# A change to a kernel

A Trainium2 kernel in Tile for eight cores. Each change is traced through the code before it is run; then its result is given, and at the end why.

## The reference

~~~python
import jax, jax.numpy as jnp
from jax import lax
import numpy as np
D_MODEL = 4096
BATCH = 1
SEQ = 256
DEPTH = 1
D_MIX = D_MODEL
HEAD_DIM = 128
W_A = 3 * D_MIX // 8
W_B = 5 * D_MIX // 16
W_C = D_MIX - W_A - W_B
H_A = W_A // HEAD_DIM
H_B = W_B // HEAD_DIM
CONV_WIDTH = 31
CHUNK = 128
POOL_WINDOWS = (2, 4, 8, 16)
N_POOL_GROUPS = len(POOL_WINDOWS)
C_GROUP = W_C // N_POOL_GROUPS
EPS = 1e-6
COL_WIDTHS = (W_A, W_A, W_A, W_B, W_B, W_B, W_C, W_C)
P_IN = 3 * W_A + 3 * W_B + 2 * W_C
SPLITS = (W_A, 2 * W_A, 3 * W_A, 3 * W_A + W_B, 3 * W_A + 2 * W_B, 3 * W_A + 3 * W_B, 3 * W_A + 3 * W_B + W_C)
kernel_name = "hybrid_conv_gmlp_pool_parallel_heads"
def _rmsnorm(x, g):
    xf = x.astype(jnp.float32)
    r = lax.rsqrt(jnp.mean(xf * xf, axis=-1, keepdims=True) + EPS)
    return (xf * r * g.astype(jnp.float32)).astype(x.dtype)
def _layernorm(x, g, b):
    xf = x.astype(jnp.float32)
    mu = jnp.mean(xf, axis=-1, keepdims=True)
    var = jnp.mean(jnp.square(xf - mu), axis=-1, keepdims=True)
    y = (xf - mu) * lax.rsqrt(var + EPS) * g.astype(jnp.float32) + b.astype(jnp.float32)
    return y.astype(x.dtype)
def _conformer_conv_branch(a_val, a_glu, conv_w, conv_b, ln_g, ln_b, pw):
    h = a_val * jax.nn.sigmoid(a_glu)
    h = lax.conv_general_dilated(
        h, conv_w[:, None, :].astype(h.dtype), window_strides=(1,),
        padding=[(CONV_WIDTH - 1, 0)],
        dimension_numbers=("NWC", "WIO", "NWC"),
        feature_group_count=h.shape[-1]) + conv_b
    h = jax.nn.silu(_layernorm(h, ln_g, ln_b))
    return h @ pw
def _gmlp_chunk_branch(u, v, ln_g, ln_b, ws, bias):
    b, s, c = v.shape
    u = jax.nn.gelu(u)
    v = _layernorm(jax.nn.gelu(v), ln_g, ln_b)
    vc = v.reshape(b, s // CHUNK, CHUNK, H_B, HEAD_DIM)
    ws_causal = jnp.tril(ws)
    sp = jnp.einsum('hpq,bnqhd->bnphd', ws_causal, vc) + bias.T[None, None, :, :, None]
    return u * sp.reshape(b, s, c)
def _pool_branch(c_in, c_w, c_scale):
    b, s, c = c_in.shape
    cf = c_in.astype(jnp.float32)
    cs = jnp.cumsum(cf, axis=1)
    count = jnp.arange(1, s + 1, dtype=jnp.float32)[:, None]
    diffs = []
    for gi, w in enumerate(POOL_WINDOWS):
        sl = slice(gi * C_GROUP, (gi + 1) * C_GROUP)
        csg = cs[..., sl]
        lag = jnp.pad(csg, ((0, 0), (w, 0), (0, 0)))[:, :s]
        mean = (csg - lag) / jnp.minimum(count, float(w))
        diffs.append(mean - cf[..., sl])
    d = jnp.stack(diffs, axis=2).astype(c_in.dtype)
    y = jnp.einsum('bsgc,gcd->bsgd', d, c_w).reshape(b, s, c)
    return y * c_scale
def setup_float32(seed: int = 0) -> dict:
    key = jax.random.key(0)
    ks = jax.random.split(key, 20)
    f32 = jnp.float32
    nrm = lambda k, shape, scale: jax.random.normal(k, shape, f32) * scale
    return {
        "x": nrm(ks[0], (BATCH, SEQ, D_MODEL), 1.0),
        "norm_g": 1.0 + nrm(ks[1], (DEPTH, D_MODEL), 0.02),
        "w_in": nrm(ks[2], (DEPTH, D_MODEL, P_IN), D_MODEL ** -0.5),
        "conv_w": nrm(ks[3], (DEPTH, CONV_WIDTH, W_A), CONV_WIDTH ** -0.5),
        "conv_b": nrm(ks[4], (DEPTH, W_A), 0.02),
        "a_ln_g": 1.0 + nrm(ks[5], (DEPTH, W_A), 0.02),
        "a_ln_b": nrm(ks[6], (DEPTH, W_A), 0.02),
        "a_pw": nrm(ks[7], (DEPTH, W_A, W_A), W_A ** -0.5),
        "b_ln_g": 1.0 + nrm(ks[8], (DEPTH, W_B), 0.02),
        "b_ln_b": nrm(ks[9], (DEPTH, W_B), 0.02),
        "b_ws": nrm(ks[10], (DEPTH, H_B, CHUNK, CHUNK), CHUNK ** -0.5),
        "b_bias": 1.0 + nrm(ks[11], (DEPTH, H_B, CHUNK), 0.02),
        "c_w": nrm(ks[12], (DEPTH, N_POOL_GROUPS, C_GROUP, C_GROUP), C_GROUP ** -0.5),
        "c_scale": 1.0 + nrm(ks[13], (DEPTH, W_C), 0.1),
        "w_out": nrm(ks[14], (DEPTH, D_MIX, D_MODEL), D_MIX ** -0.5),
        "final_g": 1.0 + nrm(ks[15], (D_MODEL,), 0.02),
    }
def reference_float32(x, norm_g, w_in, conv_w, conv_b, a_ln_g, a_ln_b, a_pw, b_ln_g, b_ln_b,
              b_ws, b_bias, c_w, c_scale, w_out, final_g):
    for l in range(DEPTH):
        h = _rmsnorm(x, norm_g[l])
        proj = h @ w_in[l]
        a_val, a_glu, a_gate, b_u, b_v, b_gate, c_in, c_gate = jnp.split(proj, SPLITS, axis=-1)
        ya = _conformer_conv_branch(a_val, a_glu, conv_w[l], conv_b[l], a_ln_g[l], a_ln_b[l], a_pw[l])
        ya = ya * jax.nn.silu(a_gate)
        yb = _gmlp_chunk_branch(b_u, b_v, b_ln_g[l], b_ln_b[l], b_ws[l], b_bias[l])
        yb = yb * jax.nn.silu(b_gate)
        yc = _pool_branch(c_in, c_w[l], c_scale[l])
        yc = yc * jax.nn.silu(c_gate)
        y = jnp.concatenate([ya, yb, yc], axis=-1) @ w_out[l]
        x = x + y
    return _rmsnorm(x, final_g)
_first_inputs = setup_float32
def setup_float32(seed=0):
    import zlib
    import numpy as np
    out = dict(_first_inputs(seed))
    spreads = {}
    factors = {'norm_g': 4.441,
     'conv_b': 33.108,
     'a_ln_g': 64.0,
     'a_ln_b': 64.0,
     'b_ln_g': 44.379,
     'b_ln_b': 40.729,
     'b_bias': 31.315,
     'final_g': 7.997,
     'c_scale': 4.339}
    for name, (base, spread) in spreads.items():
        noise = np.random.default_rng([zlib.crc32(name.encode()), seed]).standard_normal(out[name].shape)
        drawn = base * np.exp(spread * noise) if base else spread * noise
        out[name] = __import__('jax').numpy.asarray(drawn.astype(out[name].dtype))
    for name, factor in factors.items():
        out[name] = (out[name] * factor).astype(out[name].dtype)
    return out
_narrow_inputs = setup_float32
def setup_float32(seed=0):
    out = dict(_narrow_inputs(seed))
    wider = {'a_ln_g': 8.74,
     'a_ln_b': 9.02,
     'b_ln_g': 5.36,
     'b_ln_b': 5.35,
     'b_bias': 5.15,
     'c_scale': 5.21,
     'final_g': 3.18}
    for name, times in wider.items():
        mean = out[name].mean()
        out[name] = (mean + times * (out[name] - mean)).astype(out[name].dtype)
    return out
_drawn_inputs = setup_float32
def setup_float32(seed=0):
    import zlib
    import numpy as np
    out = dict(_drawn_inputs(seed))
    spreads = {}
    factors = {}
    for name, (base, spread) in spreads.items():
        noise = np.random.default_rng([zlib.crc32(name.encode()), seed]).standard_normal(out[name].shape)
        drawn = base * np.exp(spread * noise) if base else spread * noise
        out[name] = __import__('jax').numpy.asarray(drawn.astype(out[name].dtype))
    for name, factor in factors.items():
        out[name] = (out[name] * factor).astype(out[name].dtype)
    return out
def setup_inputs():
    return {k: jnp.asarray(v).astype(jnp.bfloat16) for k, v in setup_float32(0).items()}
def reference(**inputs):
    out = reference_float32(**{k: v.astype(jnp.float32) for k, v in inputs.items()})
    return jax.tree.map(lambda v: v.astype(jnp.bfloat16), out)
~~~

## The kernel

This version passes the check below.

~~~python
import numpy as np
import concourse.bass as bass
from concourse import mybir
from concourse.kernels.custom_comms.operand import DstId, remote_transfer
from concourse.libnrt import PhysicalAddress, get_dma_mask_from_physical, logical_to_physical_core_id
BF = mybir.dt.bfloat16
F32 = mybir.dt.float32
ACTF = mybir.ActivationFunctionType
ALU = mybir.AluOpType
AX = mybir.AxisListType
PE = mybir.EngineType.PE
PAIR = ("core_a", "core_b")
ALL8 = ("core_a", "core_b", "hbm")
EPS = 1e-6
GROUPS = [list(range(8))]
def input_shard_spec():
    return {
        "conv_w": (None, None, ALL8),
        "conv_b": (None, ALL8),
        "a_ln_g": (None, ALL8),
        "a_ln_b": (None, ALL8),
        "a_pw": (None, None, ALL8),
        "b_ln_g": (None, PAIR),
        "b_ln_b": (None, PAIR),
        "c_w": (None, PAIR, None, None),
        "c_scale": (None, PAIR),
        "w_out": (None, None, ALL8),
        "final_g": (ALL8,),
    }
def _pool_matrices():
    out = np.zeros((4, 128, 384), np.float32)
    for g, w in enumerate((2, 4, 8, 16)):
        m = np.zeros((256, 256), np.float32)
        for t in range(256):
            lo = max(0, t - w + 1)
            m[lo : t + 1, t] = 1.0 / min(t + 1, w)
            m[t, t] -= 1.0
        out[g, :, 0:256] = m[0:128, :]
        out[g, :, 256:384] = m[128:256, 128:256]
    return out
def _consts():
    c = np.zeros((128, 512), np.float32)
    c[:, 0:128] = np.eye(128)
    q = np.arange(128)
    c[:, 128:256] = (q[:, None] <= q[None, :])
    c[:, 256:384] = 1.0
    c[0:64, 384] = 1.0
    c[64:128, 385] = 1.0
    return c
def kernel(tc, ins, outs):
    nc = tc.nc
    x = ins["x"][0]
    w_in = ins["w_in"][0]
    w_out = ins["w_out"][0]
    out = outs[0][0]
    import ml_dtypes
    consb_d = nc.inline_tensor(_consts().astype(ml_dtypes.bfloat16), name="cons_bf16")
    pm_d = nc.inline_tensor(_pool_matrices().astype(ml_dtypes.bfloat16), name="pool_mats")
    from contextlib import ExitStack
    with ExitStack() as es:
        cpool = es.enter_context(tc.sbuf_pool(name="const", bufs=1))
        w1p = es.enter_context(tc.sbuf_pool(name="w1", bufs=5))
        xp = es.enter_context(tc.sbuf_pool(name="xin", bufs=4))
        wp = es.enter_context(tc.sbuf_pool(name="work", bufs=1))
        jp = es.enter_context(tc.sbuf_pool(name="junk", bufs=2))
        acc_p = es.enter_context(tc.psum_pool(name="acc", bufs=1))
        tr_p = es.enter_context(tc.psum_pool(name="trp", bufs=4))
        gAa = cpool.tile([128, 256], BF, name="gAa")
        gAb = cpool.tile([64, 256], BF, name="gAb")
        stB = cpool.tile([128, 8, 4], F32, name="stB")
        stA = cpool.tile([128, 8, 4], F32, name="stA")
        hall = cpool.tile([128, 12, 256], BF, name="hall")
        gG = cpool.tile([128, 384], BF, name="gG")
        y1a = cpool.tile([128, 8, 512], BF, name="y1a")
        y1m = cpool.tile([128, 4, 256], BF, name="y1m")
        yAa = cpool.tile([128, 8, 256], BF, name="yAa")
        yAm = cpool.tile([128, 4, 256], BF, name="yAm")
        zall0 = cpool.tile([128, 8, 257], F32, name="zall0")
        zall1 = cpool.tile([128, 8, 257], F32, name="zall1")
        zall = [zall0, zall1]
        shared = [gAa, gAb, stB, stA, hall, gG, y1a, y1m, yAa, yAm, zall0, zall1]
        es.enter_context(tc.manual_schedule())
        cc = es.enter_context(
            tc.collective(replica_groups=GROUPS, shared_outs=[b[:] for b in shared], sems=10)
        )
        def exchange(k, dsts, srcs):
            inc = 0
            for d, s, pat, sz in srcs:
                inc += cc.remote_dma_broadcast_einops(d, s, remote_sem=cc.sems[k], repeat=pat, sizes=sz)
            cc.wait_inc(cc.sems[k], inc, acquire=dsts)
        def swap(k, dsts, make, engines=16):
            n = 0
            for arm in tc.SwitchCoreId([mybir.EngineType.Pool], n=128):
                me = arm.pa.phys
                rank = arm.logical % 2
                to = logical_to_physical_core_id(arm.logical - rank + (rank ^ 1), 0, trn_type="TRN2")
                pa = PhysicalAddress.from_phys(to)
                free = [e for e in range(16) if get_dma_mask_from_physical(me, to) >> e & 1]
                pairs = make(rank)
                each = engines // len(pairs)
                trs = []
                for q, (d, s) in enumerate(pairs):
                    mine = free[q * each : (q + 1) * each]
                    assert len(mine) == each
                    trs.append(
                        remote_transfer(
                            dst_ids=[DstId(rid=pa.rid, pnc=pa.pnc)],
                            dma_engine_mask=sum(1 << e for e in mine),
                            remote_sem=cc.sems[k].sem,
                            src=s,
                            dst=d,
                        )
                    )
                n = each * len(pairs)
                cc.remote_dma_fused(trs)
            cc.wait_inc(cc.sems[k], n, acquire=dsts)
        def to_rank0(k, dst, src, slot):
            for arm in tc.SwitchCoreId([mybir.EngineType.Pool], n=256):
                node4 = arm.node_id_4
                rank = arm.logical % 8
                to = logical_to_physical_core_id(arm.logical - rank, node4, trn_type="TRN2")
                pa = PhysicalAddress.from_phys(to)
                mask = get_dma_mask_from_physical(arm.pa.phys, to)
                mask = sum(1 << e for e in [e for e in range(16) if mask >> e & 1][:8])
                cc.remote_dma_fused(
                    [
                        remote_transfer(
                            dst_ids=[DstId(rid=pa.rid, pnc=pa.pnc)],
                            dma_engine_mask=mask,
                            remote_sem=cc.sems[k].sem,
                            src=src,
                            dst=slot(rank),
                        )
                    ]
                )
                if rank == 0:
                    cc.wait_inc(cc.sems[k], 64, acquire=[dst])
        GATHER = "R p f -> S p R f"
        MIX = "R (p s) f -> S (R p) s f"
        warm = cpool.tile([128, 512], BF, name="warm")
        nc.vector.memset(warm[:], 0.0)
        def acc_pair(name, tag):
            return [acc_p.tile([128, 512], F32, name=f"{name}{t}", tag=f"{tag}{t}") for t in range(2)]
        pw_ = acc_pair("pwarm", "accB")
        for i in range(6):
            nc.tensor.matmul(pw_[0][:], lhsT=warm[:, 0:128], rhs=warm[:], start=True, stop=True)
        xch = []
        def load_x(i):
            xt = xp.tile([128, 2, 512], BF, name="xt")
            nc.sync.dma_start(out=xt[:], in_=x[:, 512 * i : 512 * i + 512].rearrange("(t p) k -> p t k", p=128))
            xch.append(xt)
        load_x(0)
        pid = nc.sync.partition_id()
        par = pid & 1
        pr = pid // 2
        consb = cpool.tile([128, 512], BF, name="consb")
        nc.scalar.dma_start(out=consb[:], in_=consb_d[:, :])
        ident = consb[:, 0:128]
        grow = cpool.tile([32, 128], BF, name="grow")
        nc.scalar.dma_start(out=grow[:], in_=ins["norm_g"][0].rearrange("(k p) -> k p", p=128))
        identf_t = cpool.tile([128, 128], F32, name="identf")
        nc.vector.tensor_copy(identf_t[:], ident)
        identf = identf_t[:]
        nhalf = cpool.tile([128, 2], F32, name="nhalf")
        nc.gpsimd.memset(nhalf[:], -0.5)
        hA = wp.tile([128, 286], F32, name="hA")
        hB = wp.tile([128, 158], BF, name="hB")
        nc.gpsimd.memset(hA[:, 0:30], 0.0)
        nc.gpsimd.memset(hB[0:64, 0:30], 0.0)
        def rpow(o, i):
            nc.gpsimd.tensor_tensor(out=o, in0=i, in1=nhalf[:, 0 : i.shape[1]], op=ALU.pow)
        crow = cpool.tile([34, 192], BF, name="crow")
        nc.gpsimd.dma_start(out=crow[0:31, 0:192], in_=ins["conv_w"][0])
        for r, nm in ((31, "conv_b"), (32, "a_ln_g"), (33, "a_ln_b")):
            nc.gpsimd.dma_start(out=crow[r : r + 1, 0:192], in_=ins[nm][:, :])
        for z_ in zall:
            nc.gpsimd.memset(z_[:], 0.0)
        w1 = []
        off1 = pr * 384 + par * 1536
        for i in range(8):
            if i > 0:
                load_x(i)
            wt = w1p.tile([128, 4, 384], BF, name="wt1", tag="w")
            nc.sync.dma_start(
                out=wt[:], in_=w_in[512 * i : 512 * i + 512, bass.ds(off1, 384)].rearrange("(k p) c -> p k c", p=128)
            )
            w1.append(wt)
        def wcols(i, off, n):
            wt = w1p.tile([128, 4, 384], BF, name="wt2", tag="w")
            nc.sync.dma_start(
                out=wt[:, :, 0:n],
                in_=w_in[512 * i : 512 * i + 512, bass.ds(off, n)].rearrange("(k p) c -> p k c", p=128),
            )
            return wt
        pw = cpool.tile([128, 12, 192], BF, name="pw")
        wo1 = cpool.tile([128, 8, 2, 512], BF, name="wo1")
        wo1m = cpool.tile([128, 4, 512], BF, name="wo1m")
        woA = cpool.tile([128, 8, 512], BF, name="woA")
        woAm = cpool.tile([128, 4, 512], BF, name="woAm")
        def dram(t, off, ap):
            return bass.AP(tensor=t.tensor, offset=t.offset + off, ap=ap)
        YB, YC = 1536, 2816
        a_pw = ins["a_pw"][0]
        late = []
        for r in range(0, 8, 2):
            late.append((woA[:, r : r + 2, :], dram(w_out, 192 * r * 512, [[512, 128], [512 * 192, 2], [1, 512]])))
        wo1_loads = []
        for j in range(2):
            for q, base in ((0, YC), (1, YB)):
                for e in range(2):
                    wo1_loads.append(
                        (
                            wo1[:, 4 * e + q : 4 * e + q + 3 : 2, j, :],
                            dram(w_out, (base + 128 * j + 640 * e) * 512, [[512, 128], [512 * 320, 2], [1, 512]]),
                        )
                    )
        smalls = []
        for r in range(8):
            ra, rb = 192 * r + 64 * (r % 2), 192 * r + 128 * (1 - r % 2)
            smalls.append((pw[16 * r : 16 * r + 16, 0:8, :], dram(a_pw, ra * 192, [[8 * 192, 16], [192, 8], [1, 192]])))
            smalls.append((pw[16 * r : 16 * r + 16, 8:12, :], dram(a_pw, rb * 192, [[4 * 192, 16], [192, 4], [1, 192]])))
        for r in range(8):
            smalls.append(
                (woAm[16 * r : 16 * r + 16, :, :], dram(w_out, (192 * r + 128) * 512, [[2048, 16], [512, 4], [1, 512]]))
            )
        for r in range(8):
            base = (YB if r % 2 else YC) + 320 * (r // 2) + 256
            smalls.append((wo1m[16 * r : 16 * r + 16, :, :], dram(w_out, base * 512, [[2048, 16], [512, 4], [1, 512]])))
        tail_loads = wo1_loads[4:]
        def load(q, n=1):
            for _ in range(min(n, len(q))):
                d, s = q.pop(0)
                nc.sync.dma_start(out=d, in_=s)
        late += wo1_loads[:4]
        w2, w3, w4 = [], [], []
        for i in range(8):
            w2.append(wcols(i, pr * 320 + (8448 - par * (8448 - 5888)), 320))
        for i in range(8):
            w3.append(wcols(i, pr * 384 + 3072 + par * (1536 - pr * 64), 384))
            load(smalls, 2)
            if i % 2 == 1:
                load(late)
        for i in range(8):
            w4.append(wcols(i, pr * 320 + (9728 - par * (9728 - 7168)), 320))
            load(smalls)
            if i % 2 == 1:
                load(late)
        load(smalls, 100)
        def psum_tr(shape, dt=BF):
            return tr_p.tile(shape, dt, name="ptr", tag="tr")
        gcol = cpool.tile([128, 32], F32, name="gcol")
        p0 = psum_tr([128, 32])
        nc.tensor.transpose(p0[:], grow[:], ident[0:32, 0:32])
        nc.vector.tensor_copy(gcol[:], p0[:])
        xT = cpool.tile([128, 32, 256], BF, name="xT")
        ss = wp.tile([128, 2, 8], F32, name="ss")
        acc1 = acc_pair("acc1", "accA")
        M1 = (0, 256, 128)
        def x_transposes(i):
            pt = psum_tr([128, 4, 256])
            for k in range(4):
                for t in range(2):
                    nc.tensor.transpose(
                        pt[:, k, 128 * t : 128 * t + 128], xch[i][:, t, 128 * k : 128 * k + 128], ident
                    )
            for t in range(2):
                jk = jp.tile([128, 512], BF, name="jk", tag="jk")
                nc.scalar.activation(jk[:], xch[i][:, t, :], ACTF.Square, accum_out=ss[:, t, i : i + 1])
            return pt
        pidv = nc.vector.partition_id()
        parv = pidv & 1
        npar = 1 - parv
        even = (pidv // 2) * 2
        partner = even + npar
        ccol = cpool.tile([128, 2, 34], F32, name="ccol")
        diag = cpool.tile([128, 31, 128], BF, name="diag")
        def conv_rows():
            crow2 = cpool.tile([34, 256], BF, name="crow2")
            nc.vector.tensor_copy(crow2[:, 0:128], crow[:, bass.ds(parv * 64, 128)])
            for d in (128, 192):
                nc.vector.tensor_copy(crow2[:, d : d + 64], crow[:, bass.ds(npar * 128, 64)])
            ps = []
            for h in range(2):
                p1 = psum_tr([128, 34])
                nc.tensor.transpose(p1[:], crow2[:, 128 * h : 128 * h + 128], ident[0:34, 0:34])
                ps.append(p1)
            return ps
        def conv_cols(ps):
            for h, p1 in enumerate(ps):
                nc.vector.tensor_scalar(ccol[:, h, 0:31], p1[:, 0:31], 0.5, None, op0=ALU.mult)
                nc.vector.tensor_copy(ccol[:, h, 31:34], p1[:, 31:34])
        def build_diag(lo, hi):
            for k in range(lo, min(hi, 31)):
                nc.scalar.activation(diag[:, k, :], ident, ACTF.Copy, scale=ccol[:, 1, k : k + 1])
        def p1_chunk(i):
            for k in range(4):
                kt = 4 * i + k
                for m in range(3):
                    nc.tensor.matmul(
                        acc1[m // 2][:, 256 * (m % 2) : 256 * (m % 2) + 256],
                        lhsT=w1[i][:, k, M1[m] : M1[m] + 128],
                        rhs=xT[:, kt, :],
                        start=(kt == 0 and m != 1),
                        stop=(kt == 31),
                        skip_group_check=True,
                    )
        pt = x_transposes(0)
        def x_evict(i, pt):
            nc.vector.tensor_tensor(
                out=xT[:, 4 * i : 4 * i + 4, :],
                in0=pt[:],
                in1=gcol[:, 4 * i : 4 * i + 4].unsqueeze(2).to_broadcast([128, 4, 256]),
                op=ALU.mult,
            )
        for i in range(7):
            x_evict(i, pt)
            pt = x_transposes(i + 1)
            if i == 6:
                ssum = wp.tile([128, 2], F32, name="ssum")
                nc.vector.reduce_sum(ssum[:], ss[:], axis=AX.X)
                rcol = cpool.tile([128, 2], F32, name="rcol")
                nc.vector.tensor_scalar(ssum[:], ssum[:], 1.0 / 4096, EPS, op0=ALU.mult, op1=ALU.add)
                rpow(rcol[:], ssum[:])
            if i == 3:
                rows = conv_rows()
            p1_chunk(i)
            if i == 3:
                conv_cols(rows)
            if i >= 4:
                build_diag(2 * (i - 4), 2 * (i - 3))
        prb = psum_tr([128, 256], F32)
        for t in range(2):
            nc.tensor.matmul(
                prb[:, 128 * t : 128 * t + 128],
                lhsT=rcol[:, t : t + 1].to_broadcast([128, 128]),
                rhs=identf,
                start=True,
                stop=True,
            )
        x_evict(7, pt)
        build_diag(6, 31)
        p1_chunk(7)
        rbc = cpool.tile([128, 256], F32, name="rbc")
        nc.vector.tensor_copy(rbc[:], prb[:])
        def token_phase(ws_, acc, n, lo=0, hi=8):
            for i in range(lo, hi):
                order = [(k, t) for k in range(4) for t in range(2)] if i < 7 else [(k, t) for t in range(2) for k in range(4)]
                for k, t in order:
                    kt = 4 * i + k
                    nc.tensor.matmul(
                        acc[t][:, 0:n],
                        lhsT=xT[:, kt, 128 * t : 128 * t + 128],
                        rhs=ws_[i][:, k, 0:n],
                        start=(kt == 0),
                        stop=(kt == 31),
                    )
        own = wp.tile([128, 2, 512], BF, name="own")
        for h in range(2):
            nc.vector.tensor_tensor(
                out=own[0:64, h, 256:512], in0=acc1[1][64 * h : 64 * h + 64, 0:256],
                in1=rbc[64 * h : 64 * h + 64, :], op=ALU.mult,
            )
        nc.vector.tensor_tensor(
            out=own[:, :, 0:256],
            in0=acc1[0][:].rearrange("p (h f) -> p h f", h=2),
            in1=rbc[:].unsqueeze(1).to_broadcast([128, 2, 256]),
            op=ALU.mult,
        )
        swap(
            0, [gAa[:], gAb[:]],
            lambda r: [(gAa[:], own[:, 1 - r, 0:256]), (gAb[:], own[0:64, 1 - r, 256:512])],
        )
        pidg = nc.gpsimd.partition_id()
        pm = cpool.tile([128, 384], BF, name="pm")
        nc.gpsimd.dma_start(out=pm[:], in_=pm_d[bass.ds(pidg // 2, 1), :, :].rearrange("o p t -> p (o t)"))
        ws = cpool.tile([128, 5, 128], BF, name="ws")
        brow = cpool.tile([5, 128], BF, name="brow")
        WS_SLOT = {0: 0, 2: 1, 4: 2, 1: 3, 3: 4}
        h0 = ((pidg // 2) * 5) // 2
        h1 = ((pidg // 2) * 5 + 1) // 2
        for lo, n, h in ((0, 3, h0), (3, 2, h1)):
            nc.gpsimd.dma_start(out=ws[:, lo : lo + n, :], in_=ins["b_ws"][0][bass.ds(h, n), :, :].rearrange("o p q -> p o q"))
            nc.gpsimd.dma_start(out=brow[lo : lo + n, :], in_=ins["b_bias"][0][bass.ds(h, n), :])
        lngB = cpool.tile([128, 320], BF, name="lngB")
        lnbB = cpool.tile([128, 320], BF, name="lnbB")
        cscB = cpool.tile([128, 320], BF, name="cscB")
        fgB = cpool.tile([128, 512], BF, name="fgB")
        cw = cpool.tile([80, 4, 320], BF, name="cw")
        nc.gpsimd.dma_start(out=cw[:], in_=ins["c_w"][0, 0].rearrange("(k p) c -> p k c", p=80))
        nc.gpsimd.dma_start(out=lngB[:], in_=ins["b_ln_g"][:, :].to_broadcast([128, 320]))
        nc.gpsimd.dma_start(out=lnbB[:], in_=ins["b_ln_b"][:, :].to_broadcast([128, 320]))
        nc.gpsimd.dma_start(out=cscB[:], in_=ins["c_scale"][:, :].to_broadcast([128, 320]))
        xres = cpool.tile([128, 2, 512], BF, name="xres")
        va = wp.tile([128, 2, 256], BF, name="va")
        vb = wp.tile([64, 2, 256], BF, name="vb")
        nc.vector.tensor_copy(va[:, bass.ds(parv, 1), :], own[:, bass.ds(parv, 1), 0:256])
        nc.vector.tensor_copy(vb[:, bass.ds(parv, 1), :], own[0:64, bass.ds(parv, 1), 256:512])
        nc.vector.tensor_copy(vb[:, bass.ds(npar, 1), :], gAb[:].unsqueeze(1))
        nc.vector.tensor_copy(va[:, bass.ds(npar, 1), :], gAa[:].unsqueeze(1))
        sgA = wp.tile([128, 256], F32, name="sgA")
        sgB = wp.tile([64, 256], F32, name="sgB")
        nc.scalar.activation(sgA[:], va[:, 1, :], ACTF.Tanh, scale=0.5)
        nc.scalar.activation(sgB[:], vb[:, 1, :], ACTF.Tanh, scale=0.5)
        nc.vector.scalar_tensor_tensor(hA[:, 30:286], sgA[:], 1.0, va[:, 0, :], op0=ALU.add, op1=ALU.mult)
        nc.vector.scalar_tensor_tensor(hB[0:64, 30:158], sgB[:, 0:128], 1.0, vb[:, 0, 0:128], op0=ALU.add, op1=ALU.mult)
        nc.vector.scalar_tensor_tensor(hB[64:128, :], sgB[:, 98:256], 1.0, vb[:, 0, 98:256], op0=ALU.add, op1=ALU.mult)
        cA = wp.tile([128, 256], F32, name="cA")
        cB = wp.tile([128, 128], F32, name="cB")
        cA2 = wp.tile([128, 256], F32, name="cA2")
        def conv_taps(lo, hi):
            for k in range(lo, hi):
                acc = cA if k % 2 == 0 else cA2
                if k == 0:
                    nc.vector.tensor_scalar(
                        acc[:], hA[:, 0:256], ccol[:, 0, 0:1], ccol[:, 0, 31:32], op0=ALU.mult, op1=ALU.add
                    )
                elif k == 1:
                    nc.vector.tensor_scalar(acc[:], hA[:, 1:257], ccol[:, 0, 1:2], None, op0=ALU.mult)
                else:
                    nc.vector.scalar_tensor_tensor(
                        acc[:], hA[:, k : k + 256], ccol[:, 0, k : k + 1], acc[:], op0=ALU.mult, op1=ALU.add
                    )
            if hi == 31:
                nc.vector.tensor_tensor(out=cA[:], in0=cA[:], in1=cA2[:], op=ALU.add)
        conv_taps(0, 20)
        acc2 = acc_pair("acc2", "accB")
        token_phase(w2, acc2, 320)
        cin = wp.tile([128, 2, 320], BF, name="cin")
        gv = wp.tile([128, 2, 320], F32, name="gv")
        stb = wp.tile([128, 4], F32, name="stb")
        for t in range(2):
            nc.scalar.activation(cin[:, t, :], acc2[t][:, 0:320], ACTF.Copy, scale=rcol[:, t : t + 1])
        for t in range(2):
            nc.scalar.activation(
                gv[:, t, :], acc2[t][:, 0:320], ACTF.Gelu_apprx_tanh, scale=rcol[:, t : t + 1],
                accum_out=stb[:, t : t + 1],
            )
            jk = jp.tile([128, 320], F32, name="jk", tag="jk")
            nc.scalar.activation(jk[:], gv[:, t, :], ACTF.Square, accum_out=stb[:, 2 + t : 3 + t])
        exchange(1, [stB[:]], [(stB[:], stb[:], GATHER, None)])
        acc3 = acc_pair("acc3", "accA")
        token_phase(w3, acc3, 384, 0, 1)
        wsT = cpool.tile([128, 5, 128], BF, name="wsT")
        p2 = psum_tr([128, 5, 128])
        for j in range(5):
            nc.tensor.transpose(p2[:, j, :], ws[:, j, :], ident)
        nc.vector.tensor_tensor(
            out=wsT[:], in0=p2[:], in1=consb[:, 128:256].unsqueeze(1).to_broadcast([128, 5, 128]), op=ALU.mult
        )
        bcol = cpool.tile([128, 5], F32, name="bcol")
        p3 = psum_tr([128, 5])
        nc.tensor.transpose(p3[:], brow[:], ident[0:5, 0:5])
        for j in range(5):
            nc.vector.tensor_copy(bcol[:, j : j + 1], p3[:, WS_SLOT[j] : WS_SLOT[j] + 1])
        token_phase(w3, acc3, 384, 1, 2)
        dT = wp.tile([80, 4, 256], BF, name="dT")
        for m in range(4):
            pd = psum_tr([80, 256], F32)
            nc.tensor.matmul(pd[:], lhsT=cin[:, 0, 80 * m : 80 * m + 80], rhs=pm[:, 0:256], start=True, stop=False)
            nc.tensor.matmul(
                pd[:, 128:256], lhsT=cin[:, 1, 80 * m : 80 * m + 80], rhs=pm[:, 256:384], start=False, stop=True
            )
            nc.scalar.activation(dT[:, m, :], pd[:], ACTF.Copy)
        token_phase(w3, acc3, 384, 2, 3)
        pcB = psum_tr([128, 128], F32)
        for k in range(31):
            nc.tensor.matmul(pcB[:], lhsT=diag[:, k, :], rhs=hB[:, k : k + 128], start=(k == 0), stop=(k == 30))
        conv_taps(20, 31)
        cAb = wp.tile([128, 2, 256], BF, name="cAb")
        cBb = wp.tile([128, 2, 128], BF, name="cBb")
        nc.scalar.activation(cAb[:, 0, :], cA[:], ACTF.Copy)
        nc.scalar.activation(cAb[:, 1, :], cA[:], ACTF.Square)
        nc.scalar.activation(cB[:], pcB[:], ACTF.Identity, bias=ccol[:, 1, 31:32])
        token_phase(w3, acc3, 384, 3, 4)
        nc.scalar.activation(cBb[:, 0, :], cB[:], ACTF.Copy)
        nc.scalar.activation(cBb[:, 1, :], cB[:], ACTF.Square)
        bsum = wp.tile([128, 4], F32, name="bsum")
        nc.vector.reduce_sum(bsum[:], stB[:, 1:8:2, :].rearrange("p r f -> p f r"), axis=AX.X)
        bmu = wp.tile([128, 2], F32, name="bmu")
        bvar = wp.tile([128, 2], F32, name="bvar")
        nc.vector.tensor_scalar(bmu[:], bsum[:, 0:2], 1.0 / 1280, None, op0=ALU.mult)
        nc.vector.tensor_tensor(out=bvar[:], in0=bmu[:], in1=bmu[:], op=ALU.mult)
        nc.vector.scalar_tensor_tensor(bvar[:], bsum[:, 2:4], 1.0 / 1280, bvar[:], op0=ALU.mult, op1=ALU.subtract)
        nc.vector.tensor_scalar(bvar[:], bvar[:], 0.0, EPS, op0=ALU.max, op1=ALU.add)
        rpow(bvar[:], bvar[:])
        psA = psum_tr([128, 4], F32)
        for a in range(2):
            nc.tensor.matmul(
                psA[:, 2 * a : 2 * a + 2], lhsT=cBb[:, a, :], rhs=consb[:, 384:386],
                start=(a == 0), stop=False, skip_group_check=True,
            )
            for t in range(2):
                nc.tensor.matmul(
                    psA[:, 2 * a + t : 2 * a + t + 1], lhsT=cAb[:, a, 128 * t : 128 * t + 128],
                    rhs=consb[:, 256:257], start=False, stop=True, skip_group_check=True,
                )
        sta = wp.tile([128, 4], F32, name="sta")
        nc.vector.tensor_copy(sta[:], psA[:])
        exchange(3, [stA[:]], [(stA[:], sta[:], GATHER, None)])
        token_phase(w3, acc3, 384, 4, 7)
        asum = wp.tile([128, 4], F32, name="asum")
        nc.vector.reduce_sum(asum[:], stA[:].rearrange("p r f -> p f r"), axis=AX.X)
        amv = wp.tile([128, 2, 2], F32, name="amv")
        nc.vector.tensor_scalar(amv[:, 0, :], asum[:, 0:2], 1.0 / 1536, None, op0=ALU.mult)
        nc.vector.tensor_tensor(out=amv[:, 1, :], in0=amv[:, 0, :], in1=amv[:, 0, :], op=ALU.mult)
        nc.vector.scalar_tensor_tensor(
            amv[:, 1, :], asum[:, 2:4], 1.0 / 1536, amv[:, 1, :], op0=ALU.mult, op1=ALU.subtract
        )
        nc.vector.tensor_scalar(amv[:, 1, :], amv[:, 1, :], 0.0, EPS, op0=ALU.max, op1=ALU.add)
        rpow(amv[:, 1, :], amv[:, 1, :])
        vn = wp.tile([128, 2, 320], BF, name="vn")
        nc.vector.scalar_tensor_tensor(bmu[:], bmu[:], -1.0, bvar[:], op0=ALU.mult, op1=ALU.mult)
        for t in range(2):
            nc.scalar.activation(
                gv[:, t, :], gv[:, t, :], ACTF.Identity, scale=bvar[:, t : t + 1], bias=bmu[:, t : t + 1]
            )
        nc.gpsimd.tensor_tensor(
            out=gv[:], in0=gv[:], in1=lngB[:].unsqueeze(1).to_broadcast([128, 2, 320]), op=ALU.mult
        )
        nc.gpsimd.tensor_tensor(
            out=vn[:], in0=gv[:], in1=lnbB[:].unsqueeze(1).to_broadcast([128, 2, 320]), op=ALU.add
        )
        psB = psum_tr([128, 2, 256], F32)
        for a in range(2):
            for t in range(2):
                nc.tensor.matmul(
                    psB[:, a, 128 * t : 128 * t + 128],
                    lhsT=amv[:, a, t : t + 1].to_broadcast([128, 128]), rhs=identf, start=True, stop=True,
                )
        mu = psB[:, 0, :]
        var = psB[:, 1, :]
        nc.vector.tensor_tensor(out=cA[:], in0=cA[:], in1=mu, op=ALU.subtract)
        nc.vector.tensor_tensor(out=cA[:], in0=cA[:], in1=var, op=ALU.mult)
        for hlf in range(2):
            ps_ = slice(64 * hlf, 64 * hlf + 64)
            ts_ = slice(128 * hlf, 128 * hlf + 128)
            nc.vector.tensor_tensor(out=cB[ps_, :], in0=cB[ps_, :], in1=mu[ps_, ts_], op=ALU.subtract)
            nc.vector.tensor_tensor(out=cB[ps_, :], in0=cB[ps_, :], in1=var[ps_, ts_], op=ALU.mult)
        hnA = wp.tile([128, 256], BF, name="hnA")
        hnB = wp.tile([64, 256], BF, name="hnB")
        nc.scalar.activation(hnA[:], cA[:], ACTF.Silu, scale=ccol[:, 0, 32:33], bias=ccol[:, 0, 33:34])
        for hlf in range(2):
            ps_ = slice(64 * hlf, 64 * hlf + 64)
            nc.scalar.activation(
                hnB[:, 128 * hlf : 128 * hlf + 128], cB[ps_, :], ACTF.Silu,
                scale=ccol[ps_, 1, 32:33], bias=ccol[ps_, 1, 33:34],
            )
        exchange(
            4,
            [hall[:]],
            [
                (hall[:, 0:8, :], hnA[:], MIX, {"s": 8}),
                (hall[:, 8:12, :], hnB[:], MIX, {"s": 4}),
            ],
        )
        token_phase(w3, acc3, 384, 7, 8)
        g3 = wp.tile([128, 2, 2, 192], BF, name="g3")
        for t in range(2):
            nc.scalar.activation(
                g3[:, :, t, :], acc3[t][:, 0:384].rearrange("p (h c) -> p h c", h=2), ACTF.Silu, scale=rcol[:, t : t + 1]
            )
        swap(2, [gG[:]], lambda r: [(gG[:], g3[:, 1, :, :].rearrange("p t c -> p (t c)"))])
        gu = wp.tile([128, 2, 320], F32, name="gu")
        for t in range(2):
            nc.scalar.activation(gu[:, t, :], acc3[t][:, 0:320], ACTF.Gelu_apprx_tanh, scale=rcol[:, t : t + 1])
        dum = wp.tile([128, 1], F32, name="dum")
        nc.scalar.activation(dum[:], rcol[:, 0:1], ACTF.Silu)
        acc4 = acc_pair("acc4", "accB")
        token_phase(w4, acc4, 320, 0, 1)
        token_phase(w4, acc4, 320, 1, 2)
        ybr = wp.tile([128, 2, 640], F32, name="ybr")
        for t in range(2):
            pyc = psum_tr([128, 320], F32)
            for q in range(4):
                nc.tensor.matmul(
                    pyc[:], lhsT=dT[:, q, 128 * t : 128 * t + 128], rhs=cw[:, q, :], start=(q == 0), stop=(q == 3)
                )
            nc.vector.tensor_tensor(out=ybr[:, 0, 320 * t : 320 * t + 320], in0=pyc[:], in1=cscB[:], op=ALU.mult)
        for t in range(2):
            psp = psum_tr([128, 320], F32)
            for j in range(5):
                nc.tensor.matmul(
                    psp[:, 64 * j : 64 * j + 64], lhsT=wsT[:, WS_SLOT[j], :], rhs=vn[:, t, 64 * j : 64 * j + 64],
                    start=True, stop=True,
                )
            yb = wp.tile([128, 320], F32, name=f"yb{t}")
            nc.vector.tensor_tensor(
                out=yb[:].rearrange("p (j d) -> p j d", d=64),
                in0=psp[:].rearrange("p (j d) -> p j d", d=64),
                in1=bcol[:].unsqueeze(2).to_broadcast([128, 5, 64]),
                op=ALU.add,
            )
            nc.vector.tensor_tensor(out=ybr[:, 1, 320 * t : 320 * t + 320], in0=yb[:], in1=gu[:, t, :], op=ALU.mult)
        ga = wp.tile([128, 2, 384], BF, name="ga")
        nc.vector.tensor_copy(ga[:, 0, :], g3[:, 0, :, :].rearrange("p t c -> p (t c)"))
        nc.vector.tensor_copy(ga[:, 1, :], gG[:])
        token_phase(w4, acc4, 320, 2, 3)
        def y_transpose(dst, src, lo, n, act=False):
            pt = psum_tr([128, 256])
            for t in range(2):
                nc.tensor.transpose(pt[0:n, 128 * t : 128 * t + 128], src[:, t, lo : lo + n], ident)
            if act:
                nc.scalar.activation(dst, pt[0:n, :], ACTF.Copy)
            else:
                nc.vector.tensor_copy(dst, pt[0:n, :])
        ya = wp.tile([128, 2, 192], BF, name="ya")
        for t in range(2):
            pya = psum_tr([128, 192], F32)
            for s in range(12):
                nc.tensor.matmul(
                    pya[:], lhsT=hall[:, s, 128 * t : 128 * t + 128], rhs=pw[:, s, :], start=(s == 0), stop=(s == 11)
                )
            nc.vector.tensor_tensor(
                out=ya[:, t, :], in0=pya[:],
                in1=ga[:, bass.ds(parv, 1), 192 * t : 192 * t + 192].rearrange("p o f -> p (o f)"), op=ALU.mult,
            )
        token_phase(w4, acc4, 320, 3, 4)
        yAT = wp.tile([128, 256], BF, name="yAT")
        yATm = wp.tile([64, 256], BF, name="yATm")
        y_transpose(yAT[:], ya, 0, 128)
        y_transpose(yATm[:], ya, 128, 64)
        exchange(6, [yAa[:], yAm[:]], [(yAa[:], yAT[:], GATHER, None), (yAm[:], yATm[:], MIX, {"s": 4})])
        token_phase(w4, acc4, 320, 4, 8)
        g4 = wp.tile([128, 2, 320], F32, name="g4")
        y1 = wp.tile([128, 2, 320], BF, name="y1")
        for t in range(2):
            nc.scalar.activation(g4[:, t, :], acc4[t][:, 0:320], ACTF.Silu, scale=rcol[:, t : t + 1])
            nc.vector.tensor_tensor(
                out=y1[:, t, :],
                in0=ybr[:, bass.ds(parv, 1), 320 * t : 320 * t + 320].rearrange("p o f -> p (o f)"),
                in1=g4[:, t, :], op=ALU.mult,
            )
        y1T = wp.tile([128, 2, 256], BF, name="y1T")
        y1Tm = wp.tile([64, 256], BF, name="y1Tm")
        accz = acc_pair("accz", "accA")
        ga_ = [(yAa[:, r, :], woA[:, r, :]) for r in range(8)] + [(yAm[:, q, :], woAm[:, q, :]) for q in range(4)]
        gb_ = [(y1a[:, r, 0:256], wo1[:, r, 0, :]) for r in range(8)]
        gc_ = [(y1a[:, r, 256:512], wo1[:, r, 1, :]) for r in range(8)]
        gc_ += [(y1m[:, q, :], wo1m[:, q, :]) for q in range(4)]
        steps = [(t, yw) for t in range(2) for yw in ga_] + [(t, yw) for t in range(2) for yw in gb_ + gc_]
        accz1b = acc_p.tile([128, 256], F32, name="accz1b", tag="accB0")
        halves = [[(accz[0][:], 0, 512)], [(accz[1][:, 0:256], 0, 256), (accz1b[:], 256, 512)]]
        def w_out_steps(lo, hi):
            for q in range(lo, hi):
                t, (yt, wt) = steps[q]
                for acc, c0, c1 in halves[t]:
                    nc.tensor.matmul(
                        acc, lhsT=yt[:, 128 * t : 128 * t + 128], rhs=wt[:, c0:c1], start=(q in (0, 12)), stop=False,
                    )
                    if q in (43, 63):
                        nc.tensor.matmul(acc, lhsT=ident, rhs=xres[:, t, c0:c1], start=False, stop=True)
        w_out_steps(0, 4)
        y_transpose(y1Tm[:], y1, 256, 64)
        for j in range(2):
            y_transpose(y1T[:, j, :], y1, 128 * j, 128, act=(j == 1))
        exchange(
            5, [y1a[:], y1m[:]],
            [(y1m[:], y1Tm[:], MIX, {"s": 4}), (y1a[:], y1T[:].rearrange("p j t -> p (j t)"), GATHER, None)],
        )
        nc.scalar.dma_start(out=xres[:], in_=x[:, bass.ds(nc.scalar.partition_id() * 512, 512)].rearrange("(t p) c -> p t c", p=128))
        for d, sr in tail_loads:
            nc.scalar.dma_start(out=d, in_=sr)
        nc.scalar.dma_start(out=fgB[:], in_=ins["final_g"][:].unsqueeze(0).to_broadcast([128, 512]))
        w_out_steps(4, 64)
        for t in range(2):
            zs = wp.tile([128, 257], F32, name=f"zs{t}")
            sq = wp.tile([128, 2], F32, name=f"sq{t}")
            zb = zs[:, 0:256].bitcast(BF)
            for q, (acc, c0, c1) in enumerate(halves[t]):
                jk = jp.tile([128, 512], F32, name="jk", tag="jk")
                nc.scalar.activation(jk[:, c0:c1], acc, ACTF.Square, accum_out=sq[:, q : q + 1])
            for acc, c0, c1 in reversed(halves[t]):
                nc.vector.tensor_tensor(out=zb[:, c0:c1], in0=acc, in1=fgB[:, c0:c1], op=ALU.mult)
            if t == 0:
                nc.vector.tensor_copy(zs[:, 256:257], sq[:, 0:1])
            else:
                nc.vector.tensor_tensor(out=zs[:, 256:257], in0=sq[:, 0:1], in1=sq[:, 1:2], op=ALU.add)
            to_rank0(7 + t, zall[t][:], zs[:], lambda r, t=t: zall[t][:, r, :])
        for t in range(2):
            zz = wp.tile([128, 1], F32, name=f"zz{t}")
            nc.vector.reduce_sum(zz[:], zall[t][:, :, 256:257].rearrange("p r f -> p f r"), axis=AX.X)
            nc.vector.tensor_scalar(zz[:], zz[:], 1.0 / 4096, EPS, op0=ALU.mult, op1=ALU.add)
            rpow(zz[:], zz[:])
            for c in range(4):
                o = w1p.tile([128, 2, 512], BF, name="o", tag="w")
                nc.vector.tensor_scalar(
                    o[:], zall[t][:, 2 * c : 2 * c + 2, 0:256].bitcast(BF), zz[:], None, op0=ALU.mult
                )
                nc.sync.dma_start(
                    out=out[128 * t : 128 * t + 128, 1024 * c : 1024 * c + 1024],
                    in_=o[:].rearrange("p r f -> p (r f)"),
                )
~~~

## The check

Each version is built for the chip and then run in the instruction-level simulator with its race detector on. The run must end, and the outputs must be finite and agree with the reference within bounds. A version can fail by a data race, a semaphore race, a deadlock, NaN or inf, wrong values, a read of memory that it has not written, or a refusal by the build. The simulator fills memory that was never written with NaN and refuses most reads of bytes that still belong to an earlier tile. Tile gives a tile its slot at its first write; tiles of one tag take their slots in the order in which the code first writes them, while other ready work may be reordered; a deadlock over slots is found when the kernel is built.

## Change 1, to the kernel above

~~~diff
--- before.py
+++ after.py
@@ -174,7 +174,7 @@
         for r, nm in ((31, "conv_b"), (32, "a_ln_g"), (33, "a_ln_b")):
             nc.gpsimd.dma_start(out=crow[r : r + 1, 0:192], in_=ins[nm][:, :])
         for z_ in zall:
-            nc.gpsimd.memset(z_[:], 0.0)
+            nc.gpsimd.memset(z_[:], 1.0)
         w1 = []
         off1 = pr * 384 + par * 1536
         for i in range(8):
@@ -226,7 +226,6 @@
         for r in range(8):
             base = (YB if r % 2 else YC) + 320 * (r // 2) + 256
             smalls.append((wo1m[16 * r : 16 * r + 16, :, :], dram(w_out, base * 512, [[2048, 16], [512, 4], [1, 512]])))
-        tail_loads = wo1_loads[4:]
         def load(q, n=1):
             for _ in range(min(n, len(q))):
                 d, s = q.pop(0)
@@ -246,6 +245,8 @@
             if i % 2 == 1:
                 load(late)
         load(smalls, 100)
+        wo1_late = wo1_loads[4:]
+        load(wo1_late, 4)
         def psum_tr(shape, dt=BF):
             return tr_p.tile(shape, dt, name="ptr", tag="tr")
         gcol = cpool.tile([128, 32], F32, name="gcol")
@@ -658,35 +659,48 @@
             [(y1m[:], y1Tm[:], MIX, {"s": 4}), (y1a[:], y1T[:].rearrange("p j t -> p (j t)"), GATHER, None)],
         )
         nc.scalar.dma_start(out=xres[:], in_=x[:, bass.ds(nc.scalar.partition_id() * 512, 512)].rearrange("(t p) c -> p t c", p=128))
-        for d, sr in tail_loads:
-            nc.scalar.dma_start(out=d, in_=sr)
         nc.scalar.dma_start(out=fgB[:], in_=ins["final_g"][:].unsqueeze(0).to_broadcast([128, 512]))
         w_out_steps(4, 64)
-        for t in range(2):
+        def send_z(t):
             zs = wp.tile([128, 257], F32, name=f"zs{t}")
             sq = wp.tile([128, 2], F32, name=f"sq{t}")
             zb = zs[:, 0:256].bitcast(BF)
-            for q, (acc, c0, c1) in enumerate(halves[t]):
+            def square(q):
+                acc, c0, c1 = halves[t][q]
                 jk = jp.tile([128, 512], F32, name="jk", tag="jk")
-                nc.scalar.activation(jk[:, c0:c1], acc, ACTF.Square, accum_out=sq[:, q : q + 1])
-            for acc, c0, c1 in reversed(halves[t]):
+                nc.scalar.activation(jk[:, c0:c1], acc, ACTF.Square, scale=1.0 / 64, accum_out=sq[:, q : q + 1])
+            def weigh(q):
+                acc, c0, c1 = halves[t][q]
                 nc.vector.tensor_tensor(out=zb[:, c0:c1], in0=acc, in1=fgB[:, c0:c1], op=ALU.mult)
             if t == 0:
-                nc.vector.tensor_copy(zs[:, 256:257], sq[:, 0:1])
+                square(0)
+                weigh(0)
+                nc.vector.tensor_scalar(zs[:, 256:257], sq[:, 0:1], EPS / 8, None, op0=ALU.add)
             else:
-                nc.vector.tensor_tensor(out=zs[:, 256:257], in0=sq[:, 0:1], in1=sq[:, 1:2], op=ALU.add)
-            to_rank0(7 + t, zall[t][:], zs[:], lambda r, t=t: zall[t][:, r, :])
-        for t in range(2):
+                square(0)
+                weigh(1)
+                square(1)
+                weigh(0)
+                nc.vector.scalar_tensor_tensor(
+                    zs[:, 256:257], sq[:, 0:1], EPS / 8, sq[:, 1:2], op0=ALU.add, op1=ALU.add
+                )
+            to_rank0(7 + t, zall[t][:], zs[:], lambda r: zall[t][:, r, :])
+        def z_scale(t):
             zz = wp.tile([128, 1], F32, name=f"zz{t}")
             nc.vector.reduce_sum(zz[:], zall[t][:, :, 256:257].rearrange("p r f -> p f r"), axis=AX.X)
-            nc.vector.tensor_scalar(zz[:], zz[:], 1.0 / 4096, EPS, op0=ALU.mult, op1=ALU.add)
             rpow(zz[:], zz[:])
-            for c in range(4):
+            return zz
+        def z_out(t, zz):
+            for lo, hi in ((0, 1), (1, 2), (2, 4), (4, 6), (6, 8)):
                 o = w1p.tile([128, 2, 512], BF, name="o", tag="w")
-                nc.vector.tensor_scalar(
-                    o[:], zall[t][:, 2 * c : 2 * c + 2, 0:256].bitcast(BF), zz[:], None, op0=ALU.mult
+                n = hi - lo
+                nc.vector.tensor_scalar(o[:, 0:n, :], zall[t][:, lo:hi, 0:256].bitcast(BF), zz[:], None, op0=ALU.mult)
+                nc.sync.dma_start(
+                    out=out[128 * t : 128 * t + 128, 512 * lo : 512 * hi],
+                    in_=o[:, 0:n, :].rearrange("p r f -> p (r f)"),
                 )
-                nc.sync.dma_start(
-                    out=out[128 * t : 128 * t + 128, 1024 * c : 1024 * c + 1024],
-                    in_=o[:].rearrange("p r f -> p (r f)"),
-                )
+        send_z(0)
+        zz0 = z_scale(0)
+        send_z(1)
+        z_out(0, zz0)
+        z_out(1, z_scale(1))
~~~

### Trace

1. The diff in order.
   - `zall0`, `zall1` memset value goes from 0.0 to 1.0.
   - `tail_loads` is dropped. `wo1_late = wo1_loads[4:]` goes out on the sync queue after `load(smalls, 100)`, writing `wo1[:, ..., 1, :]`.
   - The scalar-queue loop over `tail_loads` goes away.
   - The tail becomes `send_z`, `z_scale`, `z_out`. `Square` gains `scale=1.0 / 64`; EPS/8 is added into column 256 of `zs`; the mean-and-EPS line goes.
   - Output is cut into five pieces per `t` (tag "w", 5 slots), and the call order becomes send 0, scale 0, send 1, out 0, scale/out 1. Semaphores 7 and 8 are used.

2. Memset. Does any core still compute a power of zero? On ranks 1..7 nothing arrives in `zall`, since every arm sends to `arm.logical - rank`. There `reduce_sum` over column 256 now gives 8 × 1.0 = 8, and 8^-0.5 is about 0.354. With 0.0 and no EPS it would have been inf; the new value prevents that. The data columns hold 0x3F800000, read as bf16 pairs 0.0 and 1.0, so results stay finite. Those cores' `out` changes from zeros to finite values. Zeros did not equal the reference either, so the passing check cannot have been comparing those cores' outputs as full results. Rank 0 has all eight slots overwritten, its own included, because the `rank == 0` arm also sends.

3. Moved loads. Who writes `wo1[:, :, 1, :]` before `gc_` reads it? `wo1_loads` is filled with j = 0 first: entries 0..3 are j=0 and 4..7 are j=1. `late += wo1_loads[:4]` takes the first four into a separate list, so popping `late` leaves `wo1_loads` intact. `late` holds 4 + 4 = 8 entries, popped at odd i in the w3 and w4 loops, four each, so all go. `load(wo1_late, 4)` pops the remaining four. Destinations `4e+q : 4e+q+3 : 2` give rows (0,2), (4,6), (1,3), (5,7): all eight. Every byte is written under the same name.

4. Can the sync queue now block for ever? Tag "w" sees w1 0..7, w2 8..15, w3 16..23, w4 24..31. `w4[7]` is index 31, so it takes the slot of index 26, `w4[2]`, freed by `token_phase(w4, acc4, 320, 2, 3)`. The sync queue then runs the last 8 `smalls` (32 − 16 − 8) and the four new loads. The tensor work through phase (2,3) needs none of those four: `pw` is the first 16 smalls and `wo1` is first used in `w_out_steps`. The first `gc_` step on `wo1[..., 1, :]` is after 12 + 12 + 8 = 32 steps, in `w_out_steps(4, 64)`. The new loads wait for no slot of their own, as `wo1` is a `bufs=1` constant. No cycle. The loads are ordinary HWDGE copies, legal on the sync queue, and Tile supplies the completion wait.

5. Arithmetic. `Square` with scale 1/64 yields x²/4096; the Trainium skill's ScalarE page states the scale is applied before the function. Column 256 is sum/4096 + EPS/8 from each rank; over eight ranks that is mean + EPS. For t=0, `sq[:, 0:1]` comes from the single 512-wide half. For t=1, `(sq0 + EPS/8) + sq1` covers both halves. `sq[:, 1:2]` is never read for t=0, so its unwritten byte range does no harm. `rpow` then sees the full mean square plus EPS, equal to the former value.

6. PSUM and the engines. For t=0, `square(0)` on ScalarE and `weigh(0)` on VectorE read the same bank; read against read collides on the chip by the skill's PSUM page. Tile tracks same-bank pairs of two engines and serializes them. For t=1, `square(0)` reads `accz[1]` while `weigh(1)` reads `accz1b`, tag accB0, another bank. They then exchange banks, with the dependency between engines tracked each way. All operands of the new vector instructions are [128,1] F32 in SBUF, with immediate EPS/8: legal. The `jk` tag rotates over two slots with unchanged maximum size.

7. New order around the gather. Could rank 0 stall its peers? On rank 0, Pool issues its t=0 send, then waits semaphore 7 for 64 = 8 senders × 8 engines. `reduce_sum(zall0)` follows on VectorE, ahead of `weigh(1)` for t=1. So rank 0's t=1 send now waits for all peers' t=0 sends. Those peers need only exchange 5 to have completed, whose sends rank 0 queued earlier on Pool. Peers do not wait on 7 or 8. Rank 0's `rpow` on Pool needs `reduce_sum`, which needs the already met wait. Then t=1 needs semaphore 8, fed by rank 0's own send and by peers that depend on nothing from rank 0's tail. The chain is acyclic.

8. Races on `zall`. A peer can run ahead and write `zall1` on rank 0 while rank 0 reads `zall0`. They are separate tiles, so no byte is shared. Rank 0 reads `zall1` only in `z_scale(1)`, after `cc.wait_inc(cc.sems[8], 64, acquire=[dst])`. The memsets on Pool precede `rpow(rcol[:], ssum[:])` on Pool, `rcol` goes into the `stb` that exchange 1 sends, and every peer waits for exchange 1, so remote writes come after them. On rank 0, semaphores 7 and 8 each have one wait and one set of increments; nothing else raises them there, and index 8 fits `sems=10`. `lambda r: zall[t][:, r, :]` binds the parameter `t` of each call and is run within it, so no late binding slips in.

9. Output pieces. The pairs (0,1), (1,2), (2,4), (4,6), (6,8) cover r = 0..7 once. For (1,2), `zall[t][:, 1:2, 0:256].bitcast(BF)` is [128,1,512] starting at byte 1028, a multiple of 4. The DMA goes to columns 512..1024, 512 wide, and `o[:, 0:1, :]` flattens to 512. For (4,6), columns 2048..3072 match 2 × 512. Only the written part `0:n` of `o` is read. Ten `o` tiles rotate through five slots: the sixth waits for the first one's output DMA, which waits on its own vector write. The first five reuse weight slots whose matmuls are finished well before.

10. Weighing. The riskiest new access is `reduce_sum` of `zall0` placed before `send_z(1)` on VectorE; the wait on 64 in `to_rank0`, fed by peers that wait on nothing later, closes it. The zero-power hazard is closed by the memset of 1.0. A small doubt remains over how outputs of ranks 1..7 are handled, which the printed lines do not show. The forecast is a pass.

Verdict before the run: it passes the check (chance of passing: 90 in 100).

### Result

The version passed the check.

## Why change 1 passed

A near version produced NaN or inf:

~~~text
concourse.bass_interp.WorkerFailure: Worker process crashed during simulation: 2 (exit code 1), 3 (exit code 1), 4 (exit code 1), 5 (exit code 1), 6 (exit code 1), 7 (exit code 1), 8 (exit code 1)
Worker 2 raised bass_rust.NonfiniteError: zz0_1741 has 128 nonfinite elements, 100%
(The other workers' errors are in this exception's `raised`, and on stderr.)
~~~

From that version to this one:

~~~diff
--- before.py
+++ after.py
@@ -175,5 +175,5 @@
             nc.gpsimd.dma_start(out=crow[r : r + 1, 0:192], in_=ins[nm][:, :])
         for z_ in zall:
-            nc.gpsimd.memset(z_[:], 0.0)
+            nc.gpsimd.memset(z_[:], 1.0)
         w1 = []
         off1 = pr * 384 + par * 1536
~~~

The fragile place is the power on the cores that receive nothing. `to_rank0` sends every row to `arm.logical - rank`, so on the seven other cores of the group `zall` keeps its memset value, yet each still runs `z_scale`. The change removed `nc.vector.tensor_scalar(zz[:], zz[:], 1.0 / 4096, EPS, ...)` and put `EPS / 8` in the sent column, so no local EPS guards `rpow(zz[:], zz[:])`, an exponent of -0.5. `nc.gpsimd.memset(z_[:], 1.0)` does: the sum over eight slots is 8, and the power is about 0.354.

The near version differs only in that line. With 0.0 the sum is 0 and the power infinite, matching `zz0_1741 has 128 nonfinite elements, 100%` and the seven workers named, 2 to 8; the unnamed first is likely rank 0. In the earlier kernel the same zeros were harmless because EPS was added locally. This rule comes from the code and the message.

On rank 0, the count of 64, eight senders of eight, orders `reduce_sum` through `acquire=[dst]`, and eight shares of `EPS / 8` restore EPS.

On a chip. No chip run of this version is shown, and a pass in the simulator leaves that open.

The trace in hindsight. Step 2 decided it, naming the zero sum and the infinity that the memset of 1.0 prevents. Step 7 is false where it says Pool "then waits semaphore 7 for 64": by default `cc.wait_inc` executes nothing and holds no engine; later accesses to `zall0` wait, and `reduce_sum` is the first. Its sentence "Peers do not wait on 7 or 8" is false too: `reduce_sum` stands after the join of the arms, so on every core it waits for the largest count, 64, which the join itself pads up on the cores whose arm announced none. Step 8 is false where it says rank 0 reads `zall1` only in `z_scale(1)`: `z_out` reads it as well, though after that `reduce_sum`. Its acyclic conclusion stands, since peers' sends need nothing from rank 0's tail. Recounts hold: `w4[7]` takes the slot of `w4[2]`; `gc_` starts at step 32; the five pieces cover eight ranks. Step 2's claim that the other cores' outputs are not compared in full is an inference about unprinted checker lines; the pass agrees with it. Step 10's doubt about those outputs is settled by the pass.

To carry over. When a change moves an epsilon from the receiver's reduction into the data that is sent, check what the cores that receive nothing compute from their initial fill, especially before a negative power.
